# A change to a kernel

A Trainium2 kernel in raw Bass. Each change is traced through the code before it is run; then its result is given, and at the end why.

## The inputs

From the reference program:

~~~python
D_MODEL = 1024
BATCH = 1
SEQ = 256
DEPTH = 2
N_MIXERS = 2
N_A = (DEPTH + 1) // N_MIXERS
N_B = DEPTH // N_MIXERS
S5_WIDTH = D_MODEL
S5_GROUP = 16
S5_GROUPS = S5_WIDTH // S5_GROUP
S5_STATE = 64
S5_CHUNK = 128
S5_DT_MIN = 1e-3
S5_DT_MAX = 1e-1
N_HEADS = 8
HEAD_DIM = D_MODEL // N_HEADS
ATTN_WIDTH = N_HEADS * HEAD_DIM
MOBA_BLOCK = 256
MOBA_TOPK = 3
Q_BLOCK = 128
ROPE_THETA = 500000.0
ROT_DIM = HEAD_DIM // 4
D_FF = 2816
MACARON_WEIGHT = 0.5
EPS = 1e-6
GRID_W = 64
HEAD_DIM_2 = 64
ROPE_THETA_2 = 10000.0
NEG_INF = -1e30
A_HEADS = 8
A_KV_HEADS = 2
B_HEADS = 8
B_BRANCHES = ((128, 1), (512, 4), (2048, 16))
NUM_BUCKETS = 32
REL_MAX_DISTANCE = 1024
C_HEADS = 16
C_Q_RANK = 256
C_KV_RANK = 128
C_NOPE_DIM = 64
C_ROPE_DIM = 32
C_V_DIM = 64
D_FF_2 = 4 * D_MODEL
A_Q_W = A_HEADS * HEAD_DIM_2
A_KV_W = A_KV_HEADS * HEAD_DIM_2
B_W = B_HEADS * HEAD_DIM_2
AB_IN_W = A_Q_W + 2 * A_KV_W + 3 * B_W
AB_OUT_IN = A_Q_W + B_W
C_QK_DIM = C_NOPE_DIM + C_ROPE_DIM
def setup_inputs(seed=0):
    out = dict(first_inputs(seed))
    for name, value in second_inputs(seed + 1).items():
        if name != "x":
            out[name + "_2"] = value
    return out
def setup_inputs(seed=0):
    import zlib
    import numpy as np
    out = dict(_drawn_inputs(seed))
    spreads = {}
    factors = {'ffn_norm': 3.06,
     'mix_norm': 4.856,
     's5_a_re': 8.0,
     'moba_q_norm': 8.0,
     'moba_k_norm': 8.0,
     'norm_mix_g_2': 7.587,
     'norm_mlp_g_2': 2.716,
     'a_q_norm_g_2': 8.0,
     'a_k_norm_g_2': 8.0,
     'rel_bias_2': 3.854,
     'c_q_norm_g_2': 8.0,
     'c_kv_norm_g_2': 8.0,
     'final_norm_g_2': 2.713}
    for name, (base, spread) in spreads.items():
        noise = np.random.default_rng([zlib.crc32(name.encode()), seed]).standard_normal(out[name].shape)
        drawn = base * np.exp(spread * noise) if base else spread * noise
        out[name] = __import__('jax').numpy.asarray(drawn.astype(out[name].dtype))
    for name, factor in factors.items():
        out[name] = (out[name] * factor).astype(out[name].dtype)
    return out
~~~

## The kernel

This version passes the check below. Parts that the changes do not touch are left out, as marked.

~~~python
from contextlib import ExitStack
import numpy as np
import concourse.bass as bass
from concourse import mybir
ALU = mybir.AluOpType
ACT = mybir.ActivationFunctionType
AX = mybir.AxisListType
F32 = mybir.dt.float32
F32R = mybir.dt.float32r
BF16 = mybir.dt.bfloat16
P = 128
T = 256
# ... lines 13 to 28 left out
STAGES = [("ffn0", 3 * FFN_IT), ("s5", 12), ("ffn1", 3 * FFN_IT), ("ffn2", 3 * FFN_IT), ("moba", 16),
          ("ffn3", 3 * FFN_IT), ("ab", 13), ("mlp0", 2 * MLP_IT), ("mla", 9), ("mlp1", 2 * MLP_IT)]
FIRST = {}
# ... lines 32 to 55 left out
def build(nc, wstream, xT, params, tgain, s5b, s5c, causal, onehot, logn, relb, out, scratch,
# ... lines 57 to 64 left out
    def sb(name, shape, dt=F32, where=None):
        size = (2 if dt == BF16 else 4) * int(np.prod(shape[1:]))
        off = at[0] if where is None else where
        if where is None:
# ... lines 69 to 72 left out
    with ctx:
# ... lines 74 to 163 left out
        def at_iter(base, per, i):
            return base if i is None else i * per + base
# ... lines 166 to 207 left out
        for st, rows in TOK.items():
# ... lines 209 to 225 left out
        for hs in HEADS.values():
            for n, hd in enumerate(hs):
                hd["n_bias"] = sum(x["bias"] is not None for x in hs[:n])
# ... lines 229 to 250 left out
        def evacuated(st, c):
            if c["v"]:
                return S(st + "_evac"), sum(x["v"] is not None for x in TOK[st][:c["q"] + 1])
# ... lines 254 to 261 left out
        def _(sp):
            def load(n, i, slot):
                if i is not None or n >= NSLOT:
                    sp.wait_ge(S("wlo_ready"), at_iter(n - NSLOT + 1, NSLOT, i))
                src = wstream[n] if i is None else wstream[bass.ds(i * NSLOT + n, 1)].rearrange("o p c -> (o p) c")
                sp.dma_start(raw[:, slot, :], src).then_inc(S(f"raw_landed{slot}"), 16)
            def load_half(n, half):
                c = slice(half * CH // 2, (half + 1) * CH // 2)
                sp.dma_start(raw[:, n, c], wstream[n][:, c])\
                    .then_inc(S(f"half_landed{n}" if half == 0 else f"raw_landed{n}"), 16)
            def load_x(b):
                t = slice(2 * b, 2 * b + 2)
                sp.dma_start(h[:, t, :], xT.rearrange("(k p) t -> p k t", p=P)[:, t, :]).then_inc(S(f"x_loaded{b}"), 16)
            load_half(0, 0)
            sp.dma_start(par[:, 0:C_SD], params[:, 0:C_SD]).then_inc(S("gains_loaded"), 16)
            load_x(0)
            load_x(1)
            load_half(0, 1)
            load_x(2)
            load_x(3)
            load_half(1, 0)
            load_half(1, 1)
            sp.dma_start(par[:, C_SD:C_END], params[:, C_SD:C_END]).then_inc(S("par_loaded"), 16)
            load(2, None, 2)
            F5 = FIRST["s5"]
            with sp.Fori(0, F5 // NSLOT) as i:
                for n in range(NSLOT):
                    load(NSLOT + n, i, n)
            def one(n):
                load(n, None, n % NSLOT)
            def store_u(q):
                sp.wait_ge(S("s5_u"), q + 1)
                for x in range(2):
                    sp.dma_start(turned_u[x, 2 * q:2 * q + 2].rearrange("j i c e t -> (c e) (j i) t"),
                                 sq[64 * x:64 * x + 64, 2 * q:2 * q + 2, :].rearrange("p j (i t) -> p (j i) t", i=NPH))\
                        .then_inc(S("s5_ustored"), 16)
            def load_u(q):
                sp.wait_ge(S("s5_ustored"), 32 * (q + 1))
                for x in range(2):
                    sp.dma_start(uP[64 * x:64 * x + 64, 2 * q:2 * q + 2, :, :].rearrange("p j e t -> p j (e t)"),
                                 turned_u[x, 2 * q:2 * q + 2].rearrange("j i c e t -> (i c) j (e t)"))\
                        .then_inc(S("s5_uturned"), 16)
            def store_k():
                sp.wait_ge(S("s5_kc"), 2)
                for r in range(4):
                    sp.dma_start(turned_k[:, :, :, r, :].rearrange("g c j n -> (g c) j n"),
                                 us[32 * r:32 * r + 32, :, :].rearrange("p m (j n) -> p (m j) n", n=64))\
                        .then_inc(S("s5_kstored"), 16)
            def load_k():
                sp.wait_ge(S("s5_kstored"), 64)
                sp.wait_ge(S("s5_kcleared"), 1)
                for g in range(2):
                    for l in range(NPH):
                        row = 64 * g + 16 * l
                        sp.dma_start(Kp[row:row + 16, :, 16 * l:64],
                                     turned_k[g].rearrange("c j r n -> c (j r) n")[:, :, 0:64 - 16 * l])\
                            .then_inc(S("s5_kturned"), 16)
            def turn_y(j):
                sp.wait_ge(S("s5_g"), j + 1)
                sp.dma_start(turned_y[j].rearrange("x m c e t -> (x m c) (e t)"), gs[:, j % 2, :])\
                    .then_inc(S("s5_ystored"), 16)
                sp.wait_ge(S("s5_ystored"), 16 * (j + 1))
                for x in range(2):
                    sp.dma_start(sq[64 * x:64 * x + 64, j, :].rearrange("p (m t) -> p m t", m=NPH),
                                 turned_y[j, x].rearrange("m c e t -> (c e) m t")).then_inc(S("s5_yturned"), 16)
            one(F5 + 3)
            one(F5 + 4)
            sp.wait_ge(S("hidden_lo_ready"), FFN_IT)
            sp.dma_start(gs[:, 0, 0:KT * 16], params[:, C_DD:C_ALL]).then_inc(S("dd_loaded"), 16)
# ... lines 331 to 339 stand in the diff
            store_u(2)
            load_u(2)
# ... lines 342 to 350 stand in the diff
                for n in range(NSLOT):
                    load(NSLOT + n, i, n)
            sp.wait_ge(S("wlo_ready"), N_CHUNKS - NSLOT + 1)
            sp.dma_start(raw[:, N_CHUNKS % NSLOT, :], wstream[0]).then_inc(S(f"raw_landed{N_CHUNKS % NSLOT}"), 16)
            for pairs in ((0, 2), (2, 3), (3, 4)):
                t = slice(2 * pairs[0], 2 * pairs[1])
                sp.wait_ge(S("out_ready"), pairs[1])
                sp.dma_start(out.rearrange("(k p) t -> p k t", p=P)[:, t, :], h[:, t, :]).then_inc(S("out_stored"), 16)
            sp.wait_ge(S("out_stored"), 48)
        @block.gpsimd
        def _(pool):
            n_chain = [0]
            def chain(ins):
                n_chain[0] += 1
                ins.then_inc(S("pool_chain"), 1)
                pool.wait_ge(S("pool_chain"), n_chain[0])
            def norm_scale(k):
                for b in range(4):
                    pool.wait_ge(S("squared"), 4 * k + b + 1)
                    if b:
                        chain(pool.tensor_tensor(sq[:, 0:2, :], sq[:, 0:2, :], sq[:, 2 * b:2 * b + 2, :], ALU.add))
                    else:
                        chain(pool.tensor_tensor(sq[:, 0, :], sq[:, 0, :], power[:, 2:3].to_broadcast([P, T]), ALU.add))
                pool.tensor_tensor(sq[:, 0, :], sq[:, 0, :], sq[:, 1, :], ALU.add).then_inc(S("ss_summed"), 1)
                if token_major(k):
                    pool.wait_ge(S("ms_copied"), [n for n in range(k + 1) if token_major(n)].index(k) + 1)
                    pool.tensor_tensor(rtok[:, :], rtok[:, :], power[:, 0:1].to_broadcast([P, TT]), ALU.pow)\
                        .then_inc(S("rtok_ready"), 1)
            def token_rows(st):
                rows = [c for c in TOK[st] if c["dst"]]
                def roots(c):
                    b = c["n_dst"] % NROW
                    hn, w, _g = c["norm"]
                    pool.wait_ge(S(st + "_sq"), c["n_norm"] + 1)
                    ms = tred[b][:, :, 0:hn]
                    chain(pool.tensor_scalar(ms, ms, 1.0 / w, EPS, ALU.mult, ALU.add))
                    pool.tensor_tensor(trr[b][:, :, 0:hn], ms,
                                       power[:, 0:1].unsqueeze(2).to_broadcast([P, TT, hn]), ALU.pow)\
                        .then_inc(S(st + "_root"), 1)
                def turn_pairs(c):
                    b = c["n_dst"] % NROW
                    c0, hn, w, table, half = c["rope"]
                    pool.wait_ge(S(st + "_normed"), normed_upto(st, c))
                    cos, sin = rope(table, half)
                    x = tk[b][:, :, c0:c0 + hn * w].rearrange("p t (h d) -> p t h d", h=hn)
                    rope_steps(pool, chain, x, tsq[b][:, :, :].rearrange("p t c -> p (t c)"), cos, sin, half)
                    if c["dup"]:
                        for t in range(TT):
                            chain(pool.tensor_copy(
                                tsq[b][:, t, :].rearrange("p (v e d) -> p v e d", v=2, e=2),
                                tk[b][:, t, 0:128].rearrange("p (v d) -> p v d", v=2).unsqueeze(2)
                                .to_broadcast([P, 2, 2, 64])))
                    if c["dst"][0] == "ckv":
                        chain(pool.memset(krp[:, :, 0:64], 0.0))
                        chain(pool.tensor_copy(krp[:, :, 64:96], tk[b][:, :, 128:160]))
                    pool.nop().then_inc(S(st + "_roped"), 1)
                for n, c in enumerate(rows):
                    follows_norm = n > 0 and rows[n - 1]["norm"]
                    if c["norm"] and not follows_norm:
                        roots(c)
                    if n + 1 < len(rows) and c["norm"] and rows[n + 1]["norm"]:
                        roots(rows[n + 1])
                    if c["rope"]:
                        turn_pairs(c)
# ... lines 415 to 527 left out
        def _(pe):
# ... lines 529 to 538 left out
            def proj(n, i, bank, operand=None, wait_k=None, first_k=0, stop_k=None, after_fp32=False):
                ohi, olo = operand or (xhi, xlo)
                slot = n % NSLOT
                chunk_ready(n, i)
                if after_fp32:
                    settle(bank)
                for m in range(2 if stop_k is None else 1):
                    for k in range(first_k if m == 0 else 0, stop_k or KT):
                        if m == 0 and wait_k:
                            pe.wait_ge(*wait_k(k))
                        w = slice(m * P, (m + 1) * P)
                        last = mm3(half_bank(bank, m), whi_b[slot][:, k, w], wlo_b[slot][:, k, w],
                                   ohi[:, k, :], olo[:, k, :], k == 0, k == KT - 1)
                if stop_k is None:
                    last.then_inc(S("w_used"), 1)
# ... lines 554 to 563 left out
                    if wait_k:
                        pe.wait_ge(*wait_k(k))
                    for m in range(2):
                        w = slice(m * P, (m + 1) * P)
                        last = mm3(half_bank(bank, m), whi_b[slot][:, k, w], wlo_b[slot][:, k, w],
                                   ohi[:, k, :], olo[:, k, :], k == 0 and m == 0, k == KT - 1)
                last.then_inc(S("w_used"), 1)
            def proj_tok(n, bank, W, wait_k=None):
                slot = n % NSLOT
                chunk_ready(n, None)
                order = [(tt, k) for k in range(KT) for tt in range(TT)] if wait_k else \
                    [(tt, k) for tt in range(TT) for k in range(KT)]
                for tt, k in order:
                    if tt == 0 and wait_k:
                        pe.wait_ge(*wait_k(k))
                    t = slice(tt * P, (tt + 1) * P)
                    last = mm3(ps[:, bank, tt * 256:tt * 256 + W], xhi[:, k, t], xlo[:, k, t],
                               whi_b[slot][:, k, 0:W], wlo_b[slot][:, k, 0:W],
                               k == 0 and (tt == 0 or not wait_k), k == KT - 1)
                last.then_inc(S("w_used"), 1)
            def x_wait(k_norm):
                return lambda k: (S("xlo_ready"), KT * k_norm + k + 1)
            def stats(k, tok=False):
                pe.wait_ge(S("ss_summed"), k + 1)
                if k == 0:
                    pe.wait_ge(S("ones_set"), 2)
                if tok:
                    for tt in range(TT):
                        last = mm(ps[:, 7, tt:tt + 1], sq[:, 0, tt * P:(tt + 1) * P], ones[:, 0:1], True, True)
                else:
                    last = mm(ps[:, 7, 0:T], ones[:, :], sq[:, 0, :], True, True)
                last.then_inc(S("ss_done"), 1)
            def down(st, n, i0, i, b, first=False, final=False):
                chunk_ready(n, i)
                slot = n % NSLOT
                per = 2 if st.startswith("ffn") else 3
                pe.wait_ge(S("hidden_lo_ready"), at_iter(BEFORE[st]["hlo"] + i0 + 1, per, i))
                for dt in range(KT):
                    for f in range(2):
                        w = slice(dt * P, (dt + 1) * P)
                        last = mm3(half_bank(dt // 2, dt % 2), whi_d[slot][:, f, w], wlo_d[slot][:, f, w],
                                   hid_hi(b)[:, f, :], hid_lo(b)[:, f, :], first and f == 0 and dt % 2 == 0,
                                   final and f == 1)
                    if final and dt % 2 == 1 and dt < KT - 1:
                        last.then_inc(S("acc_done"), 1)
                last.then_inc(S("w_used"), 1)
            def start_stage(k):
                if k == 0:
                    pe.wait_ge(S("ones_set"), 2)
                else:
                    pe.wait_ge(S("h_ready"), 4 * k)
            def ffn(st):
                F, k = FIRST[st], NORM_OF[st]
                proj_first(F, 4, x_wait(k))
                start_stage(k)
                if F == 0:
                    proj_first(F + 1, 5, None)
                else:
                    proj(F + 1, None, 5)
                stats(k)
                def body(i):
                    for u in range(2):
                        b, n = (1 + u) % 2, F + 2 + 3 * u
# ... lines 627 to 633 stand in the diff
                    body(i)
                down(st, F + 3 * FFN_IT - 1, FFN_IT - 1, None, (FFN_IT - 1) % 2, final=True)
            def mlp(st):
                F, k = FIRST[st], NORM_OF[st]
                proj_first(F, 4, x_wait(k))
                stats(k)
                start_stage(k)
                def body(i):
                    for u in range(3):
                        n = F + 1 + 2 * u
                        proj(n, i, 4 + (1 + u) % 3, after_fp32=u == 0 and i is None)
                        down(st, n + 1, u, i, u, first=u == 0 and i is None)
                body(None)
                with pe.Fori(1, (MLP_IT - 1) // 3) as i:
                    body(i)
                down(st, F + 2 * MLP_IT - 1, MLP_IT - 1, None, (MLP_IT - 1) % 3, final=True)
            def s5():
                F, k = FIRST["s5"], NORM_OF["s5"]
                def turn_B(f):
                    if f >= 4:
                        pe.wait_ge(S("s5_bt"), f - 3)
                    for jj in range(8):
                        for g in range(2):
                            rows = slice(64 * g, 64 * g + 64)
                            last = mm(ps[rows, f % 4, jj * 64:(jj + 1) * 64],
                                      LB[rows, f // 4, 8 * (f % 4) + jj, :, :].rearrange("p b c -> p (b c)"),
                                      ident[rows, rows], True, True)
                    last.then_inc(S("s5_bT"), 1)
                proj_first(F, 4, x_wait(k))
                start_stage(k)
                pe.wait_ge(S("s5_prepared"), 1)
                pe.wait_ge(S("s5_spread"), 4)
                pe.wait_ge(S("par_loaded"), 16)
                for q in range(NP_S5):
                    j, r = q // 4, q % 4
                    for ri in range(2):
                        last = pe.matmul(ps[32 * r:32 * r + 32, 6, 64 * j:64 * j + 64], LBp[:, ri, q, :],
                                         CL[:, ri, q, 0:NPH, :].rearrange("p a b -> p (a b)"),
                                         start=ri == 0, stop=ri == 1, skip_group_check=True)
                last.then_inc(S("s5_kmm"), 1)
                stats(k)
                for f in range(4):
                    turn_B(f)
                proj(F + 1, None, 5)
                for f in range(4, 8):
                    turn_B(f)
                pe.wait_ge(S("s5_kc"), 2)
                proj(F + 2, None, 6)
                def drive(j):
                    if j == 0:
                        pe.wait_ge(S("s5_bt"), 8)
                    if j >= 2:
                        pe.wait_ge(S("s5_t"), j - 1)
                    pe.wait_ge(S("s5_uturned"), 32 * (j // 2 + 1))
                    for r in range(4):
                        for ri in range(2):
                            for g in range(2):
                                rows = slice(64 * g, 64 * g + 64)
                                last = mm(ps[rows, j % 2, ri * T + r * NC:ri * T + (r + 1) * NC],
                                          BT[rows, ri, 4 * j + r, :], uP[rows, j, r, :], True, True)
                    last.then_inc(S("s5_v"), 1)
                def read_out(j):
                    if j == 0:
# ... lines 697 to 735 left out
                proj(F + 3, None, 7)
# ... lines 737 to 746 left out
                proj(F + 7, None, GLU_BANKS[3])
                proj_first(F + 8, OUT_BANKS[0], lambda k: (S("s5_ylo"), k // 2 + 1), operand=(yhi, ylo))
                for q in range(1, 4):
                    proj(F + 8 + q, None, OUT_BANKS[q], operand=(yhi, ylo))
# ... lines 751 to 786 left out
            def attention(st, o_banks):
# ... lines 788 to 828 left out
                else:
                    pe.wait_ge(S(st + "_rowT"), sum(c["dst"] is not None for c in TOK[st]))
                    pe.wait_ge(S(st + "_evac"), sum(c["v"] is not None for c in TOK[st]))
                    if st == "ab":
                        pe.wait_ge(S("bvec_ready"), 1)
                for s in range(n + 3):
# ... lines 835 to 840 left out
                    if s >= n and s < n + 2:
                        k0, k1 = ((0, 4), (4, 6))[s - n]
                        proj(FO, None, o_banks[0], operand=(yhi, ylo), wait_k=head_ready, first_k=k0, stop_k=k1)
                for q in range(4):
                    proj(FO + q, None, o_banks[q], operand=(yhi, ylo), wait_k=head_ready if q == 0 else None,
# ... lines 846 to 926 left out
            ffn("ffn3")
# ... lines 928 to 941 left out
        def _(act):
            def split_hi(n, i=None):
                slot = n % NSLOT
                act.wait_ge(S(f"raw_landed{slot}"), at_iter(16 * (n // NSLOT + 1), 16 * BODY // NSLOT, i))
                if i is not None or n >= NSLOT:
                    act.wait_ge(S("w_used"), at_iter(n - NSLOT + 1, BODY, i))
                act.copy(whi[:, slot, :], raw[:, slot, :]).then_inc(S("whi_ready"), 1)
# ... lines 949 to 964 left out
            def out_projection(st, F):
                for q in range(3):
                    split_hi(F + q + 2)
                x_high(NORM_OF[st] + 1, before_last=lambda: split_hi(F + 5))
# ... lines 969 to 977 left out
            def hidden(st, i0, i, b, per, n_old):
                act.wait_ge(S("hidden_ready"), at_iter(BEFORE[st]["hid"] + i0 + 1, per, i))
                if n_old is not None:
# ... lines 981 to 994 left out
            def ffn(st):
                F = FIRST[st]
                if F:
                    split_hi(F + 2)
                    root(NORM_OF[st])
                    split_hi(F + 3)
# ... lines 1001 to 1003 left out
                split_hi(F + 4)
                hidden(st, 0, None, 0, 2, None)
                if F == 0:
                    first_c()
                def body(i, after=None):
                    for u in range(2):
                        c = F + 2 + 3 * u
                        if u or i is not None:
                            split_hi(c + 2, i)
                        split_hi(c + 3, i)
                        silu(st, 1 + u, i)
                        hidden(st, 1 + u, i, (1 + u) % 2, 2, F + 3 * (1 + u) - 2)
                        split_hi(c + 4, i)
                        if after and u == 0:
                            after()
                body(None)
                last = (FFN_IT - 1) // 2 - 1
                with act.Fori(1, last + (1 if F else 0)) as i:
                    body(i)
                if F == 0:
                    body(last, after=spread)
                split_hi(F + 3 * FFN_IT + 1)
                x_high(NORM_OF[st] + 1, squares_after="all" if st == "ffn1" else "before")
            def mlp(st):
                F = FIRST[st]
                split_hi(F + 2)
                root(NORM_OF[st])
                hidden(st, 0, None, 0, 3, None)
                with act.Fori(0, (MLP_IT - 1) // 3) as i:
                    for u in range(3):
                        c = F + 1 + 2 * u
                        split_hi(c + 2, i)
                        hidden(st, 1 + u, i, (1 + u) % 3, 3, F + 2 * (1 + u) - 4)
                        split_hi(c + 3, i)
                if st != "mlp1":
                    split_hi(F + 2 * MLP_IT + 1)
                    x_high(NORM_OF[st] + 1)
            def s5():
                F, k = FIRST["s5"], NORM_OF["s5"]
                def copy_B(f):
                    act.wait_ge(S("s5_bT"), f + 1)
                    act.copy(BT[:, f // 4, 8 * (f % 4):8 * (f % 4) + 8, :], ps[:, f % 4, :].rearrange("p (a b) -> p a b", a=8))\
                        .then_inc(S("s5_bt"), 1)
                def gelu(j):
                    act.wait_ge(S("s5_y"), j + 1)
                    if j >= 2:
                        act.wait_ge(S("s5_ystored"), 16 * (j - 1))
                    act.activation(gs[:, j % 2, :], ps[:, 4 + j % 2, 0:T], ACT.Gelu_apprx_tanh).then_inc(S("s5_g"), 1)
                def gelu_high(j):
                    act.wait_ge(S("s5_yturned"), 32 * (j + 1))
                    act.copy(xhi[:, j, :], sq[:, j, :]).then_inc(S("s5_ghi"), 1)
                split_hi(F + 2)
                for f in range(4):
                    copy_B(f)
                root(k)
                split_hi(F + 3)
                for f in range(4, 8):
                    copy_B(f)
                split_hi(F + 4)
                split_hi(F + 5)
                split_hi(F + 6)
                for j in range(KT):
                    gelu(j)
                    if j >= 2:
                        gelu_high(j - 2)
# ... lines 1069 to 1080 stand in the diff
            def project_rows(st):
                F, k = FIRST[st], NORM_OF[st]
                waiting = []
                def evacuate(c):
                    q, bank = c["q"], 4 + c["q"] % 3
                    act.wait_ge(S("w_used"), F + q + 1)
                    if q == 0:
                        act.wait_ge(S("rtok_ready"), ("moba", "ab", "mla").index(st) + 1)
                    if c["dst"]:
                        n = c["n_dst"]
                        if n >= NROW:
                            act.wait_ge(S(st + "_rowt"), n - NROW + 1)
                        if c["norm"]:
                            hn, w, _g = c["norm"]
                            for t in range(TT):
                                for hd in range(hn):
                                    last = act.activation(
                                        tsq[n % NROW][:, t, hd * w:(hd + 1) * w],
                                        ps[:, bank, t * 256 + hd * w:t * 256 + (hd + 1) * w], ACT.Square,
                                        scale=rtok[:, t:t + 1], accum_out=tred[n % NROW][:, t, hd:hd + 1])
                            last.then_inc(S(st + "_sq"), 1)
                        for t in range(TT):
                            act.activation(tk[n % NROW][:, t, 0:c["W"]], ps[:, bank, t * 256:t * 256 + c["W"]], ACT.Copy,
                                           scale=rtok[:, t:t + 1]).then_inc(S(st + "_tk"), 1)
                    if c["v"]:
                        c0, w, v0 = c["v"]
                        for t in range(TT):
                            last = act.activation(vtok[:, t, v0:v0 + w], ps[:, bank, t * 256 + c0:t * 256 + c0 + w],
                                                  ACT.Copy, scale=rtok[:, t:t + 1])
                        last.then_inc(S(st + "_evac"), 1)
                def turned(c):
                    n = c["n_dst"]
                    bank = 2 + n % 2
                    kind, i0 = c["dst"]
                    act.wait_ge(S(st + "_rowt"), n + 1)
                    if kind in "qk":
                        dst = (qT if kind == "q" else kT)[:, i0:i0 + 2, :]
                        if c["rev"]:
                            act.copy(dst.rearrange("p m (t c) -> p (m t) c", t=TT), reversed_tiles(bank2(bank)))\
                                .then_inc(S(st + "_rowT"), 1)
                        else:
                            act.copy(dst, bank2(bank)).then_inc(S(st + "_rowT"), 1)
                    elif kind == "cq":
                        act.copy(cqhi[:, :, :], bank2(bank)).then_inc(S("mla_cqhi"), 1)
                    else:
                        act.copy(ckhi[:, :], half_bank(bank, 0)).then_inc(S("mla_ckhi"), 1)
                        act.copy(kT[64:96, 0, :], half_bank(bank, 1)[64:96]).then_inc(S("mla_kr"), 1)
                for q, c in enumerate(TOK[st]):
                    split_hi(F + q + 2)
                    if q == 0:
                        root(k)
                    if st == "mla" and q == 1:
                        turned(waiting.pop(0))
                    evacuate(c)
                    if len(waiting) == NROW or (waiting and not c["dst"]):
                        turned(waiting.pop(0))
                    if c["dst"]:
                        waiting.append(c)
                if st == "mla":
                    split_hi(F + 4)
                for c in waiting:
                    turned(c)
            def attention(st):
                F, hs = FIRST[st], HEADS[st]
                n = len(hs)
                for s in range(n + 3):
# ... lines 1147 to 1165 left out
                    if st == "mla" and s == n - 1:
                        split_hi(F + len(TOK[st]) + 4)
                    if s < n:
# ... lines 1169 to 1172 left out
                        for t in range(TT):
                            w = n_keys(hd, t)
                            if hd["bias"] is None:
# ... lines 1176 to 1181 left out
            def mla_up():
# ... lines 1183 to 1208 left out
                split_hi(F + 3)
# ... lines 1210 to 1238 left out
            split_hi(2)
# ... lines 1240 to 1244 left out
            split_hi(3)
# ... lines 1246 to 1251 left out
            ffn("ffn3")
# ... lines 1253 to 1275 left out
        def _(dve):
# ... lines 1277 to 1281 left out
            def split_lo(n, i=None):
                slot = n % NSLOT
                dve.wait_ge(S("whi_ready"), at_iter(n + 1, BODY, i))
                dve.tensor_tensor(wlo[:, slot, :], raw[:, slot, :], whi[:, slot, :], ALU.subtract)\
                    .then_inc(S("wlo_ready"), 1)
# ... lines 1287 to 1334 left out
            def hidden(st, i0, i, b, per, n_up, ahead_of_low=None):
# ... lines 1336 to 1348 left out
                if ahead_of_low is not None:
                    split_lo(ahead_of_low)
# ... lines 1351 to 1354 left out
            def ffn(st):
                F, k = FIRST[st], NORM_OF[st]
                if F:
                    split_lo(F + 2)
                    inverse_root(k)
                    gate(st, 0, None, 0, F)
                    split_lo(F + 3)
# ... lines 1362 to 1367 left out
                def body(i):
                    for u in range(2):
                        c = F + 2 + 3 * u
                        if u or i is not None:
                            split_lo(c + 2, i)
                        gate(st, 1 + u, i, (1 + u) % 2, c)
                        split_lo(c + 3, i)
                        hidden(st, 1 + u, i, (1 + u) % 2, 2, c + 1)
                        split_lo(c + 4, i)
# ... lines 1377 to 1380 left out
                if st == "ffn1":
                    advance(k + 1, 0.5, range(4), acc_landed(st, n))
                    split_lo(n + 1)
                else:
                    advance(k + 1, 0.5, range(4), acc_landed(st, n), lambda b: split_lo(n + 1) if b == 1 else None)
            def mlp(st):
                F, k = FIRST[st], NORM_OF[st]
                split_lo(F + 2)
                inverse_root(k)
                hidden(st, 0, None, 0, 3, F)
                with dve.Fori(0, (MLP_IT - 1) // 3) as i:
                    for u in range(3):
                        c = F + 1 + 2 * u
                        split_lo(c + 2, i)
                        hidden(st, 1 + u, i, (1 + u) % 3, 3, c)
                        split_lo(c + 3, i)
                n = F + 2 * MLP_IT
                if k + 1 < N_NORMS - 1:
                    advance(k + 1, 1.0, range(4), acc_landed(st, n), lambda b: split_lo(n + 1) if b == 1 else None)
                else:
                    advance_last(k + 1, acc_landed(st, n))
            def out_projection(st, F, banks, phased=False):
                advance(NORM_OF[st] + 1, 1.0, banks, lambda b: (S("w_used"), F + b + 1),
                        before=lambda b: split_lo(F + b + 2), phased=phased)
# ... lines 1405 to 1434 left out
                    chain(TT_(Q["tA"], Q["tA"], Q["tB"], op))
                    chain(TT_(Q[o], Q["tA"], Q["den"], ALU.mult))
                chain(TT_(Q["mag2"], Q["mag"], Q["mag"], ALU.mult))
                chain(TT_(Q["tA"], Q["s"], Q["s"], ALU.mult))
                chain(TS(Q["e2c"], Q["tA"], -2.0, 1.0, ALU.mult, ALU.add))
                chain(TT_(Q["tB"], Q["s"], Q["c"], ALU.mult))
                chain(TS(Q["e2s"], Q["tB"], 2.0, None, ALU.mult))
                chain(TT_(Q["mag2"], Q["mag2"], Q["mag2"], ALU.mult))
                chain(TT_(Q["tA"], Q["e2s"], Q["e2s"], ALU.mult))
                chain(TT_(Q["tB"], Q["e2s"], Q["e2c"], ALU.mult))
                chain(TS(Q["e2c"], Q["tA"], -2.0, 1.0, ALU.mult, ALU.add))
                TS(Q["e2s"], Q["tB"], 2.0, None, ALU.mult).then_inc(S("s5_coefs"), 1)
            def s5():
                F, k = FIRST["s5"], NORM_OF["s5"]
                rstd_p = rstd[:, :].rearrange("p (t i) -> p i t", i=NPH).unsqueeze(1).to_broadcast([P, 2, NPH, NC])
                def scaled(q):
                    dve.wait_ge(S("w_used"), F + q + 1)
                    for m in range(2):
                        dve.tensor_tensor(sq[:, 2 * q + m, :].rearrange("p (i t) -> p i t", i=NPH),
                                          half_bank(4 + q, m).rearrange("p (t i) -> p i t", i=NPH),
                                          rstd_p[:, m], ALU.mult).then_inc(S("s5_u" if m else "s5_u0"), 1)
                def turn_back(j):
                    b = j % 2
                    dve.wait_ge(S("s5_v"), j + 1)
                    if j >= 2:
                        dve.wait_ge(S("s5_scan"), 2 * (j - 1))
                        dve.wait_ge(S("s5_a"), 2 * (j - 1))
                    dve.tensor_tensor(t1[b][:, :, :, :], four(b), turn(Ec, j), ALU.mult)
                    dve.tensor_tensor(t2[b][:, :, :, :], four(b), turn(Es, j), ALU.mult).then_inc(S("s5_t"), 1)
                def scan(j):
                    dve.wait_ge(S("s5_a"), 2 * j + 2)
                    if j == 0:
                        dve.wait_ge(S("s5_m4"), 1)
                    if j >= 2:
                        dve.wait_ge(S("s5_p"), j - 1)
                    m = m4[:, 4 * j:4 * j + 4, :].rearrange("p r c -> p (r c)")
                    for ri in range(2):
                        dve.tensor_tensor_scan(ps[:, 2 + j % 2, ri * T:(ri + 1) * T], m,
                                               t1[j % 2][:, ri, :, :].rearrange("p r c -> p (r c)"), 0.0,
                                               ALU.mult, ALU.add).then_inc(S("s5_scan"), 1)
                def turn_on(j):
                    dve.wait_ge(S("s5_scan"), 2 * j + 2)
                    if j >= 2:
                        dve.wait_ge(S("s5_y"), j - 1)
                        dve.wait_ge(S("s5_h"), 2 * (j - 1))
                    dve.tensor_tensor(p1[j % 2][:, :, :, :], four(2 + j % 2), turn(Ec, j), ALU.mult)
                    dve.tensor_tensor(p2[j % 2][:, :, :, :], four(2 + j % 2), turn(Es, j), ALU.mult).then_inc(S("s5_p"), 1)
                def gelu_low(j):
                    dve.wait_ge(S("s5_ghi"), j + 1)
                    dve.tensor_tensor(xlo[:, j, :], sq[:, j, :], xhi[:, j, :], ALU.subtract).then_inc(S("s5_glo"), 1)
                split_lo(F + 2)
                dve.wait_ge(S("s5_kmm"), 1)
                dve.wait_ge(S("dd_loaded"), 16)
                kc = us[:, :, :].rearrange("p m (j n) -> p (m j) n", n=64)
                kps = ps[:, 6, :].rearrange("p (j n) -> p j n", n=64)
                dd = gs[:, 0, 0:KT * 16].rearrange("p (j n) -> p j n", n=16)
                dve.tensor_tensor(kc[:, :, 0:16], kps[:, :, 0:16], dd, ALU.add).then_inc(S("s5_kc"), 1)
                dve.tensor_copy(kc[:, :, 16:64], kps[:, :, 16:64]).then_inc(S("s5_kc"), 1)
                inverse_root(k)
                scaled(0)
                split_lo(F + 3)
                scaled(1)
                split_lo(F + 4)
                scaled(2)
# ... lines 1499 to 1508 stand in the diff
                    scan(j)
# ... lines 1510 to 1520 stand in the diff
                        dve.wait_ge(S("s5_ylo"), q)
# ... lines 1522 to 1527 stand in the diff
                for q, c in enumerate(TOK[st]):
                    split_lo(F + q + 2)
                    if st == "ab" and q == 0:
                        dve.wait_ge(S("bvec_sum"), 1)
                        dve.wait_ge(S("rb_loaded"), 48)
                        dve.tensor_tensor(bvec[:, :], ps[0:8, 1, :], lgn[:, :], ALU.add).then_inc(S("bvec_ready"), 1)
                    if not c["norm"]:
                        continue
                    if st == "mla" and q == 1:
                        dve.wait_ge(S("mla_cqhi"), 1)
                        dve.tensor_tensor(cqlo[:, :, :], bank2(2), cqhi[:, :, :], ALU.subtract)\
                            .then_inc(S("mla_cqlo"), 1)
                    hn, w, g = c["norm"]
                    b = c["n_dst"] % NROW
                    if c["n_norm"] == 0 and st == "moba":
                        dve.wait_ge(S("tg_loaded"), 16)
                    dve.wait_ge(S(st + "_root"), c["n_norm"] + 1)
                    dve.wait_ge(S(st + "_tk"), 2 * c["n_dst"] + 2)
                    for t in range(TT):
                        for hd in range(hn):
                            x = tk[b][:, t, hd * w:(hd + 1) * w]
                            dve.scalar_tensor_tensor(out=x, in0=x, scalar=trr[b][:, t, hd:hd + 1], in1=tg[:, g:g + w],
                                                     op0=ALU.mult, op1=ALU.mult).then_inc(S(st + "_normed"), 1)
            def attention(st, o_banks):
                F, hs = FIRST[st], HEADS[st]
                n = len(hs)
                for s in range(n + 3):
                    if s < n:
                        b, hd = s % 2, hs[s]
                        dve.wait_ge(S(st + "_sc"), s + 1)
                        if s >= 2:
                            dve.wait_ge(S(st + "_exp"), 2 * (s - 1))
                        src = bank2(b)
                        if hd["bias"] is not None:
                            if hd["n_bias"] == 0:
                                dve.wait_ge(S("mask_loaded" if st == "moba" else "bias_loaded"),
                                            16 if st == "moba" else 128)
                            for t in range(TT):
                                i = hd["bias"]
                                w = n_keys(hd, t)
                                if i == "mask":
                                    add = mask[:, t, 0:w]
                                else:
                                    row_ = biasA[:, i, :] if i < 5 else biasB[:, i - 5, :]
                                    add = row_[:, P - P * t:P - P * t + T]
                                dve.scalar_tensor_tensor(out=lg[b][:, t, 0:w], in0=ps[:, b, t * T:t * T + w],
                                                         scalar=hd["scale"], in1=add, op0=ALU.mult, op1=ALU.add)\
                                    .then_inc(S(st + "_lg"), 1)
                            dve.wait_ge(S(st + "_lg"), 2 * hd["n_bias"] + 2)
                            src = lg[b][:, :, :]
                        if hd["bias"] == "mask":
                            for t in range(TT):
                                chain(dve.reduce_max(mx[b][:, t:t + 1], lg[b][:, t, 0:n_keys(hd, t)], AX.X))
                        else:
                            chain(dve.reduce_max(mx[b][:, :], src, AX.X))
                        dve.tensor_scalar(nmx[b][:, :], mx[b][:, :], -hd["scale"] if hd["bias"] is None else -1.0,
                                          None, ALU.mult).then_inc(S(st + "_nmx"), 1)
                    if st == "mla" and s == n:
                        split_lo(F + len(TOK[st]) + 4)
                    if 0 <= s - 3 < n and hs[s - 3]["row"] + hs[s - 3]["dv"] == P:
                        tile = hs[s - 3]["tile"]
                        dve.wait_ge(S(st + "_ohi"), tile + 1)
                        dve.tensor_tensor(ylo[:, tile, :], ps[:, 4 + tile % 2, 0:T], yhi[:, tile, :], ALU.subtract)\
                            .then_inc(S(st + "_olo"), 1)
                out_projection(st, F + len(TOK[st]) + (3 if st == "mla" else 0), o_banks)
            def mla_up():
                F = FIRST["mla"] + 2
                split_lo(F + 2)
# ... lines 1596 to 1599 left out
                for u in range(4):
# ... lines 1601 to 1604 left out
                    if u == 2:
                        split_lo(F + 3)
# ... lines 1607 to 1629 left out
            split_lo(2)
            s5_angles()
            split_lo(3)
# ... lines 1633 to 1638 left out
            ffn("ffn3")
# ... lines 1640 to 1749 left out
~~~

## The check

Each version is built for the chip and then run in the instruction-level simulator with its race detector on. The run must end, and the outputs must be finite and agree with the reference within bounds. A version can fail by a data race, a semaphore race, a deadlock, NaN or inf, wrong values, a read of memory that it has not written, or a refusal by the build. The simulator fills memory that was never written with NaN and refuses most reads of bytes that still belong to an earlier tile.

## Change 1, to the kernel above

~~~diff
--- before.py
+++ after.py
@@ -331,9 +331,9 @@
             one(F5 + 5)
             store_k()
             store_u(0)
-            load_k()
             load_u(0)
             store_u(1)
+            load_k()
             one(F5 + 6)
             load_u(1)
             one(F5 + 7)
@@ -342,9 +342,9 @@
             one(F5 + 8)
             store_u(3)
             load_u(3)
-            one(F5 + 9)
             for j in range(KT):
                 turn_y(j)
+            one(F5 + 9)
             one(F5 + 10)
             one(F5 + 11)
             with sp.Fori(F5 // NSLOT + 3, N_CHUNKS // NSLOT - 1) as i:
@@ -627,7 +627,7 @@
                         proj(n, i, 4 + 2 * b, after_fp32=u == 0 and i is None)
                         if u == 0 and i is None:
                             pe.wait_ge(S("root_ready"), roots_upto(k))
-                        proj(n + 1, i, 5 + 2 * b)
+                        proj(n + 1, i, 5 + 2 * b, after_fp32=st == "ffn3" and u == 0 and i is None)
                         down(st, n + 2, u, i, u, first=u == 0 and i is None)
                 body(None)
                 with pe.Fori(1, (FFN_IT - 1) // 2) as i:
@@ -1069,12 +1069,14 @@
                 gelu_high(KT - 2)
                 gelu_high(KT - 1)
                 for q in range(4):
-                    if q:
+                    if q in (1, 2):
                         split_hi(F + 4 + q + 2)
                     act.wait_ge(S("w_used"), F + 4 + q + 1)
                     if q:
                         act.wait_ge(S("s5_us"), q)
                     act.activation(gs[:, :, :], bank2(GLU_BANKS[q]), ACT.Sigmoid).then_inc(S("s5_sig"), 1)
+                    if q == 2:
+                        split_hi(F + 9)
                     act.wait_ge(S("s5_us"), q + 1)
                     act.copy(yhi[:, 2 * q:2 * q + 2, :], us[:, :, :]).then_inc(S("s5_yhi"), 1)
                 out_projection("s5", F + 8)
@@ -1499,10 +1501,9 @@
                 split_lo(F + 5)
                 turn_back(0)
                 turn_back(1)
-                scaled(3)
                 scan(0)
                 turn_on(0)
-                split_lo(F + 6)
+                scaled(3)
                 for j in range(1, KT):
                     if j + 1 < KT:
                         turn_back(j + 1)
@@ -1510,11 +1511,12 @@
                     turn_on(j)
                     if j >= 5:
                         gelu_low(j - 5)
+                split_lo(F + 6)
                 for j in range(KT - 5, KT):
                     gelu_low(j)
                 for q in range(4):
                     t = slice(2 * q, 2 * q + 2)
-                    if q:
+                    if q in (1, 2):
                         split_lo(F + 4 + q + 2)
                     dve.wait_ge(S("s5_sig"), q + 1)
                     if q:
@@ -1522,6 +1524,7 @@
                     dve.tensor_tensor(us[:, :, :], sq[:, t, :], gs[:, :, :], ALU.mult).then_inc(S("s5_us"), 1)
                     dve.wait_ge(S("s5_yhi"), q + 1)
                     dve.tensor_tensor(ylo[:, t, :], us[:, :, :], yhi[:, t, :], ALU.subtract).then_inc(S("s5_ylo"), 1)
+                split_lo(F + 9)
                 out_projection("s5", F + 8, OUT_BANKS, phased=True)
             def project_rows(st):
                 F, k = FIRST[st], NORM_OF[st]
~~~

### Trace

1. Hunks in order.
   - SP: `load_k()` moves after `load_u(0)` and `store_u(1)` (us, Kp, uP, sq; s5_kstored, s5_kcleared, s5_ustored, s5_u).
   - SP: `one(F5 + 9)` moves behind all `turn_y(j)` (raw slot 0, wlo_ready).
   - PE: `settle` is added for ffn3's second projection, bank 5+2b.
   - ACT: `split_hi(F + 9)` moves from the start of trip q=3 to after the sigmoid of q=2 (raw, whi).
   - DVE: `scaled(3)` moves after `turn_on(0)`. `split_lo(F + 6)` moves behind the j loop and `split_lo(F + 9)` behind the GLU loop.

2. Slots. The preamble loads chunks 0, 1 and 2, and the first Fori loads three per trip from chunk 3, so NSLOT is 3. FFN_IT is 2816/256 = 11, so F5 = 33. That Fori ends at chunk 35 = F+2. The single loads still cover F+3 to F+11 in order, and the next Fori starts at i=14, chunk 45 = F+12. No chunk is lost or swapped.

3. Can `load_k` behind `store_u(1)` close a cycle? `store_u(1)` waits for s5_u 2, which `scaled(1)` gives. That needs w_used F+2, so `proj(F + 1)`. On PE only the kernel matmuls, stats and `turn_B(0..3)` stand before it, none of which reads Kp. DVE before `scaled(1)` needs `split_lo(F + 3)`, whose chunk SP issued earlier. `load_k` keeps its waits, `s5_kstored` 64 and `s5_kcleared` 1. `load_u(0)` keeps `s5_ustored` 32. It no longer follows the kstored and kcleared waits. Whether uP overlays bytes those waits protected rests on left-out allocation lines. No printed line shows such an overlap.

4. Shared counts: `store_u(1)` is still issued after the wait for 32, and `load_u(1)` after 64. The s5_uturned sequence is unchanged; `load_k` uses its own s5_kturned. The mixing of counts is not increased.

5. `scaled(3)` later: what was it holding back? It waits for w_used F+4, then reads bank 7. `scan(0)` writes bank 2, and waits for s5_a 2 and s5_m4. Bank 2 was last filled by `turn_B(6)`, copied out before `drive(0)` passed `s5_bt` 8, and `turn_back` waited for s5_v. `turn_on(0)` writes p1[0] and p2[0]. Could these overlay proj(F+3)'s operands xhi/xlo? `gelu_low(0)` fills xlo while the later `turn_on` calls still use p1, so they cannot share bytes. Consumers of u: `drive(6)` needs s5_uturned 128, so `scaled(3)`; DVE reaches it after only s5_v 2, s5_a 2 and the PE's `proj(F + 3)`. Nothing printed makes scan(0) need u tile 6.

6. `split_lo(F + 6)` after the loop. Who needs wlo_ready F+7? `one(F5 + 9)` waits for 9-3+1 = F+7. Left in its old place on SP, it would stand before `turn_y(0)`, while DVE trip j=5 runs `gelu_low(0)`, waiting on s5_ghi 1, s5_yturned 32 and so `turn_y(0)`: a cycle. The second hunk moves it behind `turn_y(7)`, which opens that cycle. `one(F5 + 8)` needs only F+6, given by `split_lo(F + 5)` before `turn_back(0)`, so `store_u(3)` and `load_u(3)` remain reachable.

7. ACT in that phase: `split_hi(F + 6)` precedes `gelu(0)`. It needs chunk F+6 (`one(F5 + 6)` waits for wlo F+4, early) and w_used F+4. It does not need the low half. Slot 0 of raw stays until `split_lo(F + 6)`, and F+9 arrives only after. PE's F+6 use comes in w_used order after F+4 and F+5; the exact lines are left out.

8. GLU trips. On q=0 neither side splits; on q=1 both split F+7, and on q=2 both split F+8 before the sigmoid. ACT then issues the sigmoid (s5_sig 3) and `split_hi(F + 9)`: w_used F+7 was already waited on by q=2, and raw F+9 needs only split_lo(F+6) and turn_y(7). DVE proceeds from s5_sig 3 to s5_us 3, so ACT returns to yhi.

9. On q=3 ACT waits for w_used F+8, `proj(F + 7)`, whose low half came at q=1. DVE waits s5_sig 4, s5_yhi 4, then does `split_lo(F + 9)`. PE's `proj_first(F + 8)` needs low half F+8 and s5_ylo 4, both earlier; F+9 follows. `one(F5 + 10)` needs wlo F+8, `one(F5 + 11)` F+9, and chunk F+12 needs F+10. All are produced in order. wlo slot 0 was last read by PE's F+6 use, covered by w_used F+7 through whi_ready. The gs and us hand-offs keep their waits.

10. `settle` for ffn3: u=0 gives b=1, bank 7, which held the stats sum. It runs inside the projection, after `pe.wait_ge(S("root_ready"), roots_upto(k))`, so the root's read is over. The body of `settle` is left out, but it already runs on bank 6 in this stage, and the projection's k=0 group start follows it.

11. Weighing: the riskiest changes are the delayed `split_lo(F + 6)`, closed by `one(F5 + 9)` standing after `turn_y`, and `scan(0)` ahead of `scaled(3)`, closed by its own s5_a and s5_m4 waits. What remains is unseen overlays and PE lines. The forecast is a pass.

Verdict before the run: it passes the check (chance of passing: 88 in 100).

### Result

The version passed the check. It also gave the right result on a Trainium2 chip.

## Why change 1 passed

A near version deadlocked:

~~~text
DeadlockException: Deadlock detected!
simulate(): machine quiescent with 8 timeline(s) still parked — deadlock:
  Core 0: ACT waits for SP, SP waits for DVE, DVE waits for ACT.
  The program has branches, so an instruction said to be still to come may never run.
  Core 0: ACT is stuck at I-9689 (Activation, kernel.py:1051): s5_ystored (Sem122) is 0 and must be >= 16. SP I-242 (DMACopy, kernel.py:321) would add 16, but comes 1 instruction after I-240, where SP is stuck; 7 more instructions would add to it.
[cut]
~~~

From that version to this one:

~~~diff
--- before.py
+++ after.py
@@ -343,7 +343,7 @@
             store_u(3)
             load_u(3)
-            one(F5 + 9)
             for j in range(KT):
                 turn_y(j)
+            one(F5 + 9)
             one(F5 + 10)
             one(F5 + 11)
~~~

The easiest place to break is the low half of chunk F+6. This change moves `split_lo(F + 6)` behind the DVE j loop. Loading F+9 reuses slot 0, and `one(F5 + 9)` waits for `wlo_ready` 33+9-3+1 = 42-3+1 = 40, which is exactly that split. In trip j=5 DVE runs `gelu_low(0)`, which waits for `s5_ghi` 1. ACT gives that in `gelu_high(0)`, after `gelu(2)`, which waits for `s5_ystored` 16, raised by the first DMA of `turn_y(0)` on SP.

The near version keeps `one(F5 + 9)` ahead of the `turn_y` loop. Its message shows ACT at `s5_ystored` 0, needing 16, with the SP DMA that would add it still behind I-240, and the ring ACT, SP, DVE, ACT. The cut message does not name what I-240 or DVE waits on. Likely they are the `wlo_ready` 40 wait and `s5_ghi` 1.

Placing `one(F5 + 9)` after all eight `turn_y(j)` keeps it right: the turns need no split of F+6, so ACT and DVE finish the loop and `split_lo(F + 6)` then releases the load. The deciding rule comes from the code and the message: a wait blocks everything behind it on its own queue, so the event it needs must not depend on that later work.

The trace in hindsight. The forecast was right. Step 6 decided it, naming the same ring through `gelu_low(0)` before any run was shown.

Step 5 says DVE reaches `scaled(3)` "after only s5_v 2, s5_a 2 and the PE's `proj(F + 3)`". False: `scan(0)` also waits for `s5_m4` 1, and `turn_on(0)` for `s5_scan` 2. Neither closes a cycle in the printed lines. Its "so they cannot share bytes" is also unproven: only `gelu_low(0)` and `gelu_low(1)` precede a later `turn_on`, so only `xlo` slices 0 and 1 are covered. Step 3's "only" is also too narrow: `proj_first(F, 4, x_wait(k))` and the waits of `start_stage(k)`, `s5_prepared`, `s5_spread` and `par_loaded` stand before `proj(F + 1)` on PE too.

Steps 3, 7 and 10 rest partly on left-out allocations, PE lines or `settle`; step 2's FFN_IT of 11 is inferred. The pass and the right chip result leave no sign of a fault there.

To carry over. When a weight split is moved later past a loop that waits on another engine, recompute the slot-reuse wait that needs it, and check that no DMA the loop depends on stands behind that wait on the same queue.
